# Two-layer adaptive-norm transformer trunk with forgetting and sparse attention

A Trainium2 kernel in raw Bass, and a series of changes to it. Each change is traced through the code, then its result is given.

The kernel runs the phase `pre` and then two layers, each a list of phases from `nsaa` to `down`; the items of these phases are main matmul steps (`M`), modulation tiles (`A`, `P`) and compression weights (`W`). The sync queue streams weights into the four-slot `raw` ring; the scalar and vector queues split those of main steps and evacuate PSUM banks 0 to 3, which the tensor queue fills. Between main steps the vector queue accumulates modulation chunks in `acc`, the tensor queue sums them over partitions into `ps[:, 7, 0:4]` in `ada_total`, and `ada_out` adds the bias and writes four `mod` columns. Bank 7 also takes half of the transposed values of `prelude` step 10 and the attention products. Counting semaphores such as `ada_used`, `ada_sum`, `mod_ready`, `o_done` and `w_used` order the queues, with affine counts inside register loops.

## The inputs

The reference program's inputs, by name, type and shape:

~~~text
x: float32 [1, 256, 2048]
c: float32 [1, 2048]
attn_norm_g: float32 [2, 2048]
ffn_norm_g: float32 [2, 2048]
w_ada: float32 [2, 2048, 12288]
b_ada: float32 [2, 12288]
w_in: float32 [2, 2048, 5664]
b_fgate: float32 [2, 8]
cmp_pos_k: float32 [2, 32, 128]
cmp_pos_v: float32 [2, 32, 128]
w_cmp1_k: float32 [2, 4096, 128]
w_cmp2_k: float32 [2, 128, 128]
w_cmp1_v: float32 [2, 4096, 128]
w_cmp2_v: float32 [2, 128, 128]
w_out: float32 [2, 2048, 2048]
w_up: float32 [2, 2048, 11264]
conv_w: float32 [2, 3, 11264]
conv_b: float32 [2, 11264]
w_down: float32 [2, 5632, 2048]
final_norm_g: float32 [2048]
~~~

## The kernel

This version passes the check below. Parts that the changes do not touch are left out, as marked.

~~~python
from contextlib import ExitStack
import numpy as np
import concourse.bass as bass
from concourse import mybir
ALU = mybir.AluOpType
ACT = mybir.ActivationFunctionType
AX = mybir.AxisListType
F32 = mybir.dt.float32
F32R = mybir.dt.float32r
P = 128
D = 2048
T = 256
TB = T // P
KT = D // P
DEPTH = 2
HD = 128
FOX = 8
NSA = 8
KV = 2
GROUP = NSA // KV
FF = 5632
FT = FF // P
D_IN = 3 * FOX * HD + FOX + NSA * HD + 6 * KV * HD + 3 * NSA
NG0 = D_IN - 3 * NSA
FF0 = 3 * FOX * HD
CB, CS = 32, 16
NC = (T - CB) // CS + 1
SCALE = 1.0 / float(np.sqrt(HD))
ROOT = float(np.sqrt(HD))
EPS = 1e-6
NEG = -1e30
TINY = 1e-30
ZQ, ZK, ZV = 0, FOX, 2 * FOX
ZNQ = 3 * FOX
ZKC, ZVC, ZKS, ZVS, ZKW, ZVW = (ZNQ + NSA + KV * n for n in range(6))
ZT = ZNQ + NSA + 6 * KV
SLOTS = 4
ASLOTS = 4
HSLOTS = 2
BANKS = 4
CHUNKS = 6 * D // 512
HIDDEN = (2, 4, 6, 7)
V_GA, V_GF = 0, KT
V_CW = 2 * KT
V_CB = V_CW + 2 * FT * 3
V_BF = V_CB + 2 * FT
V_L = V_BF + FOX
V_FIN = DEPTH * V_L
V_C = V_FIN + KT
V_BA = V_C + KT
V_N = V_BA + DEPTH * 6 * KT
M_SHA, M_SCA, M_GA, M_SHF, M_SCF, M_GF = (KT * n for n in range(6))
C_ID = 0
C_NEG = C_ID + P
C_TRI = C_NEG + P
C_COS = C_TRI + TB * T
C_SIN = C_COS + T
C_CNEG = C_SIN + T
C_C01 = C_CNEG + TB * 16
C_SEL = C_C01 + TB * 16
C_N = C_SEL + FOX
# ... lines 62 to 74 left out
    ang = (t.astype(np.float32)[:, None] * inv[None, :]).astype(np.float32).T
    c[:, C_COS:C_COS + T] = np.concatenate([np.cos(ang), np.cos(ang)])
    c[:half, C_SIN:C_SIN + T] = np.sin(ang)
    c[half:, C_SIN:C_SIN + T] = -np.sin(ang)
    for h in range(FOX):
        c[h, C_SEL + h] = 1.0
        c[32 + h, C_SEL + h] = 1.0
    return c
def tiles_of_ada(items):
    return sum({"A": 1, "P": 3}.get(x[0], 0) for x in items)
class Phase:
    def __init__(self, name, layer, iters, items, groups=0, ktiles=(), first_group=0, after=None, first_chunk=0):
        self.name, self.layer, self.iters, self.items = name, layer, iters, items
        self.groups, self.ktiles, self.first_group = groups, ktiles, first_group
        self.first_chunk = first_chunk
        self.after, self.hands_on = after, False
        if after:
            after.hands_on = True
        self.m_per = sum(x[0] == "M" for x in items)
        self.b_per = sum(x[0] == "A" for x in items)
        self.r_per = len(items) - self.b_per
        self.a_per = tiles_of_ada(items)
        self.chunks = self.b_per // KT + sum(x[0] == "P" for x in items) // (KT // 4)
def weave(groups, steps, adas=()):
    out, a = [], 0
    for n in range(groups * steps):
        out.append(("M", n // steps, n % steps))
        for _ in range(adas[n % len(adas)] if adas else 0):
            out.append(("A", a // KT, a % KT))
            a += 1
    return out
def plan():
    four = (4, 4, 4, 4)
    down = (4,) * 8 + (3,) * 4
    one = (2, 5, 5, 4)
    heads = (2, 6, 3, 5)
    half = (1, 2, 2, 2, 2, 3, 2, 2)
    ph, chunk = [], 0
    def add(name, layer, iters, items, **k):
        nonlocal chunk
        x = Phase(name, layer, iters, items, first_chunk=chunk, **k)
        chunk += x.chunks * iters
        ph.append(x)
        return x
    for l in range(DEPTH):
        if l == 0:
            add("pre", l, 8, [("P", 0, r) for r in range(KT // 4)])
        nsaa = add("nsaa", l, 3, weave(1, 4, () if l else one), groups=1, ktiles=four)
        items = weave(2, 4, () if l else one)
        for n in range(3, -1, -1):
            s = HIDDEN[n]
            at = items.index(("M", s // 4, s % 4)) + 1
            items.insert(at, ("W", 0, n))
        nsab = add("nsab", l, 1, items, groups=2, ktiles=four, first_group=3, after=nsaa)
        foxa = add("foxa", l, 1, weave(2, 4, half), groups=2, ktiles=four, after=nsab)
        add("foxb", l, 4, weave(1, 4, heads), groups=1, ktiles=four, first_group=2, after=foxa)
        add("outn", l, 2, weave(2, 2), groups=2, ktiles=(4, 4))
        add("outf", l, 2, weave(2, 2, () if l else (3, 5, 3, 5)), groups=2, ktiles=(4, 4))
        up = add("up", l, 11, weave(2, 4, () if l else (1, 2, 2, 3, 1, 2, 2, 3)), groups=2, ktiles=four)
        add("down", l, 4, weave(1, 12, (0, 1, 1, 2, 1, 2, 2, 2, 2, 2, 1, 0) if l
            else (1, 3, 3, 3, 3, 3, 2, 3, 3, 3, 3, 2)), groups=1, ktiles=down,
            after=up)
    assert chunk == DEPTH * CHUNKS
    s = m = a = b = g = r = 0
    kinds = []
    for x in ph:
        x.s0, x.m0, x.a0, x.b0, x.g0, x.r0 = s, m, a, b, g, r
        assert s % SLOTS == 0 and x.r_per % SLOTS == 0 and x.b_per % ASLOTS == 0
        assert m % HSLOTS == 0 and x.m_per % HSLOTS == 0
        kinds += [y[0] for y in x.items if y[0] != "A"] * x.iters
        s += x.r_per * x.iters
        r += BANKS * x.iters * x.groups * (x.name in ("outf", "down"))
        m += x.m_per * x.iters
        a += x.a_per * x.iters
        b += x.b_per * x.iters
        g += x.groups * x.iters
    return ph, kinds
def repeat(eng, start, end, body):
    if end - start == 1:
        body(start)
    elif end > start:
        with eng.Fori(start, end) as i:
            body(i)
class Chain:
    def __init__(self, eng, sem):
        self.eng, self.sem, self.base, self.k, self.i, self.per = eng, sem, 0, 0, None, 0
# ... lines 161 to 165 left out
    def loop(self, start, end, per, body):
        self.base, self.k = self.base + self.k, 0
        def one(i):
            self.i, self.per, self.k = i, per, 0
            self.base -= start * per
            body(i)
            self.base += start * per
            assert self.k == per, (self.k, per)
        repeat(self.eng, start, end, one)
        self.i, self.k = None, 0
        self.base += per * (end - start)
def trunk(nc, xT, par, pos, consts, w_ada, w_in, w_cmp1_k, w_cmp1_v, w_cmp2_k, w_cmp2_v,
# ... lines 178 to 186 left out
    def phase(name, l):
        return next(x for x in phases if x.name == name and x.layer == l)
    with ExitStack() as ctx:
# ... lines 190 to 196 left out
        def end_of(offset, shape):
            return offset + (int(np.prod(shape[1:])) * 4 + 31) // 32 * 32
# ... lines 199 to 270 left out
        ps = ctx.enter_context(nc.psum_tensor("ps", [P, 8, 512], F32))
        sem = {}
        def S(name):
            if name not in sem:
                sem[name] = ctx.enter_context(nc.semaphore(name))
            return sem[name]
# ... lines 277 to 304 left out
        def modc(l, tile):
            return mod[:, l * 6 * KT + tile:l * 6 * KT + tile + 1]
        def flat(tile):
            return tile.rearrange("p o t -> p (o t)")
        def rows(w, k0, kn):
            return w[k0 * P:(k0 + kn) * P, :].rearrange("(k p) n -> p k n", p=P)
        def tiles_out(x, i=None):
            n = x.iters if i is None else i
            return n * (4 * x.groups) + (BANKS + 4 * x.g0)
        def n_of(l, n):
            return (NSA + FOX) * l + n
        block = ctx.enter_context(nc.Block())
        @block.sync
        def _(sp):
            def slot_wait(s, i, x):
                if s < SLOTS:
                    return
                who, counts = {"M": (w_used, nm), "W": (w1_used, nw), "P": (pre_used, na)}[kinds[s - SLOTS]]
                c1 = counts[s - SLOTS + 1]
                if isinstance(i, int):
                    sp.wait_ge(who, c1)
                else:
                    c2 = counts[s - SLOTS + x.r_per + 1]
                    sp.wait_ge(who, (i - 1) * (c2 - c1) + c1)
            def source(x, i, item):
                kind, g, q = item
                l = x.layer
                if kind == "W":
                    w = (w_cmp1_k, w_cmp1_v)[q // 2][l]
                    return w[(q % 2) * 16 * P:(q % 2 + 1) * 16 * P, :].rearrange("(j p) n -> p j n", p=P)
                if kind == "P":
                    return rows(w_ada, 4 * q, 4)[:, :, bass.ds(i * 512, 512)]
                k0, kn = sum(x.ktiles[:q]), x.ktiles[q]
                if x.name in ("foxa", "foxb"):
                    return rows(w_in[l], k0, kn)[:, :, bass.ds(i * (512 * x.groups) + (x.first_group + g) * 512, 512)]
                if x.name in ("nsaa", "nsab"):
                    return rows(w_in[l], k0, kn)[:, :, bass.ds(i * 512 + ((x.first_group + g) * 512 + FF0 + FOX), 512)]
                if x.name in ("outn", "outf"):
                    return rows(w_out[l], k0 + (FOX if x.name == "outn" else 0), kn)[
                        :, :, bass.ds(i * (512 * x.groups) + g * 512, 512)]
                if x.name == "down":
                    return rows(w_down[l], k0, kn)[:, :, bass.ds(i * 512, 512)]
                return [rows(w_up[l], k0, kn)[:, :, bass.ds(i * 512 + (g * 256 + v * FF), 256)] for v in range(2)]
            def stream(x, i):
                for posn, item in enumerate(y for y in x.items if y[0] != "A"):
# ... lines 350 to 360 left out
                    for d_, s_ in parts:
                        sp.dma_start(d_, s_).then_inc(full[slot], 16)
            sp.dma_start(par_sb[:], par).then_inc(par_loaded, 16)
            sp.dma_start(x_sb[:], xT).then_inc(x_loaded, 16)
            for x in phases:
                if not x.r_per:
                    continue
                stream(x, 0)
                if x.name == "nsaa":
                    l = x.layer
                    if l:
                        sp.wait_ge(x_done, 2 * l)
                    sp.dma_start(c_sb[:], consts).then_inc(ext_loaded, 16)
                    sp.dma_start(w2[:, 0, :], w_cmp2_k[l]).then_inc(ext_loaded, 16)
                    sp.dma_start(w2[:, 1, :], w_cmp2_v[l]).then_inc(ext_loaded, 16)
                    sp.dma_start(pos_sb[:], pos[l]).then_inc(ext_loaded, 16)
                    sp.dma_start(wx[:, :, 0:FOX], rows(w_in[l], 0, KT)[:, :, FF0:FF0 + FOX]).then_inc(ext_loaded, 16)
                    sp.dma_start(wx[:, :, FOX:32], rows(w_in[l], 0, KT)[:, :, NG0:D_IN]).then_inc(ext_loaded, 16)
                repeat(sp, 1, x.iters, lambda i, x=x: stream(x, i))
            for q in range(4):
                sp.wait_ge(hh_ready, 4 * (2 * DEPTH) + q + 1)
                sp.dma_start(out[:, 4 * q:4 * q + 4, :], nrm[:, 4 * q:4 * q + 4, :]).then_inc(stored, 16)
            sp.wait_ge(stored, 64)
        EXT = 6 * 16
        def ring_pos(x, posn):
            return sum(y[0] != "A" for y in x.items[:posn])
        def arrived(eng, x, i, posn):
            per, n = x.r_per // SLOTS, ring_pos(x, posn)
            eng.wait_ge(full[n % SLOTS], i * (32 * per) + 32 * (x.s0 // SLOTS + n // SLOTS + 1))
        def k_end(x, q):
            return sum(x.ktiles[:q + 1])
        def early_steps(x):
            if x.name not in ("nsaa", "outn", "outf", "up"):
                return []
            return [n for n, y in enumerate(x.items) if y[0] == "M"][:HSLOTS]
        def m_pos(x, posn):
            return sum(y[0] == "M" for y in x.items[:posn])
        def m_index(x, i, posn):
            return i * x.m_per + (x.m0 + sum(y[0] == "M" for y in x.items[:posn]))
        def a_index(x, i, posn):
            return i * x.a_per + (x.a0 + tiles_of_ada(x.items[:posn]))
        @block.tensor
        def _(pe):
            pe.wait_ge(ones_ready, 1)
            pe.wait_ge(cact_ready, 1)
            def main_step(x, i, posn):
# ... lines 407 to 410 left out
                if x.name == "outn":
                    pe.wait_ge(o_done, n_of(x.layer, NSA - 1 + q))
                elif x.name == "outf":
                    pe.wait_ge(o_done, n_of(x.layer, NSA + k_end(x, q)))
                if x.name in ("nsaa", "up"):
                    pe.wait_ge(h_ready, 4 * (2 * x.layer + (x.name == "up")) + q + 1)
                if x.name == "down":
                    pe.wait_ge(act_ready, 1 + FT // 2 * x.layer + (sum(x.ktiles[:q + 1]) + 1) // 2)
                first, last = q == 0, q == len(x.ktiles) - 1
                k0, kn = sum(x.ktiles[:q]), x.ktiles[q]
                rhs = {"down": actb, "outn": ob}.get(x.name, hb)
                for b in range(BANKS):
# ... lines 423 to 429 left out
                                       start=False, stop=last and k == kn - 1)
                    if last and b < BANKS - 1:
                        mm.then_inc(bank_full, 1)
                mm.then_inc(w_used, 1)
            def ada_total(x, i, posn, start=True):
                pe.wait_ge(ada_used, a_index(x, i, posn))
                if x.name == "foxa" and m_pos(x, posn) > 3:
                    pe.wait_ge(vsw_ready, x.layer + 1)
                elif x.name == "foxb" and not (isinstance(i, int) and i == 0):
                    pe.wait_ge(o_done, i * 2 + n_of(x.layer, 0))
                for b in range(4):
                    mm = pe.matmul(ps[:, 7, b:b + 1], acc[:, b * P:(b + 1) * P], ones[:, 0:1], start=start, stop=start)
                if not start:
                    mm = pe.matmul(ps[:, 7, 0:4], ones[:], zeros[:], start=False, stop=True)
                mm.then_inc(ada_sum, 1)
            def ada_half(x, i, posn):
                r = x.items[posn][2]
                arrived(pe, x, i, posn)
                if r == 0:
                    if not (isinstance(i, int) and i == 0):
                        pe.wait_ge(mod_ready, i * x.chunks)
                    pe.matmul(ps[:, 7, 0:4], ones[:], zeros[:], start=True, stop=False)
                for b in range(4):
                    if b == 3:
                        pe.wait_ge(ada_used, a_index(x, i, posn + 1))
                    mm = pe.matmul(ps[:, 7, b:b + 1], raw[:, ring_pos(x, posn) % SLOTS, 3, b * P:(b + 1) * P],
                                   cact[:, 4 * r + 3:4 * r + 4], start=False, stop=False)
                mm.then_inc(pre_used, 1)
            def chunk_ends(x, posn):
                for n in range(posn + 1, len(x.items)):
                    if x.items[n][0] == "M":
                        return None
                    if x.items[n][0] == "A" and x.items[n][2] == KT - 1:
                        return n + 1
                return None
            def run(x, after_step=None):
                def body(i):
                    for posn, item in enumerate(x.items):
                        if item[0] == "M":
                            main_step(x, i, posn)
                            end = chunk_ends(x, posn)
                            if end:
                                ada_total(x, i, end)
                            if after_step:
                                after_step(i, m_pos(x, posn))
                        elif item[0] == "P":
                            ada_half(x, i, posn)
                            if item[2] == KT // 4 - 1:
                                ada_total(x, i, posn + 1, start=False)
                if after_step or x.name == "pre":
                    body(0)
                    repeat(pe, 1, x.iters, body)
                else:
                    repeat(pe, 0, x.iters, body)
            def norm(n):
                if n:
                    pe.wait_ge(sq_added, BANKS + KT * n)
                else:
                    pe.wait_ge(ss_ready, 1)
                pe.matmul(ps[:, 5, 0:T], ones[:], ssum[:], start=True, stop=True).then_inc(ssb_ready, 1)
            ident = c_sb[:, C_ID:C_ID + P]
            neg = c_sb[:, C_NEG:C_NEG + P]
            def prelude(l, step):
# ... lines 493 to 503 left out
                if step in HIDDEN:
# ... lines 505 to 512 left out
                    for j in range(16):
                        w = raw[:, ring_pos(x, posn) % SLOTS].rearrange("p k (j n) -> p (k j) n", n=P)[:, j, :]
                        mm = pe.matmul(ps[:, 4, 0:KV * NC], w, xb[:, kind, half * 16 + j, :],
                                       start=half == 0 and j == 0, stop=half == 1 and j == 15)
                    mm.then_inc(w1_used, 1)
                if step == 4:
                    pe.wait_ge(lf_ready, l + 1)
                    for tb in range(TB):
                        mm = pe.matmul(ps[0:FOX, 5, P:P + T], lf[:, tb, :],
                                       c_sb[:, C_TRI + tb * T:C_TRI + (tb + 1) * T],
                                       start=tb == 0, stop=tb == TB - 1)
                    mm.then_inc(cum_ready, 1)
                if step == 9:
                    compressed(l, 1)
                if step == 10:
                    pe.wait_ge(bank_free, tiles_out(phase("nsab", l)))
                    pe.wait_ge(mod_ready, phase("foxa", l).first_chunk + phase("foxa", l).chunks - 1)
                    for n, tile in enumerate((ZVS, ZVW)):
                        for g in range(KV):
                            for tb in range(TB):
                                dst = ps[:, 6 + n, (g * TB + tb) * P:(g * TB + tb + 1) * P]
                                mm = pe.transpose(dst, z[:, tile + g, tb * P:(tb + 1) * P], ident)
                    mm.then_inc(vsw_t, 1)
            def compressed(l, kind):
                pe.wait_ge(gel_ready, 2 * l + kind + 1)
                if kind == 0:
                    pe.wait_ge(bias_ready, l + 1)
                    mm = pe.matmul(ps[:, 5, 0:KV * NC], w2[:, 0, :], gel[:], start=True, stop=True)
                else:
                    pe.wait_ge(cmpc_ready, 2 * l + 1)
                    for g in range(KV):
                        mm = pe.matmul(ps[0:NC, 5, g * P:(g + 1) * P], gel[:, g * NC:(g + 1) * NC],
                                       w2[:, 1, :], start=True, stop=True)
                mm.then_inc(cmp_ready, 1)
# ... lines 547 to 558 left out
            def nsa_scores(l, i, j):
# ... lines 560 to 564 left out
                else:
                    pe.wait_ge(p_ready, n + n_of(l, 0))
                pe.wait_ge(stage_ready, n + (NSA * l + 1))
                for tb in range(TB):
# ... lines 569 to 572 left out
            def turn_cs(l, i, j):
                n = i * 2 + j
                pe.wait_ge(pn_ready, n + n_of(l, 1))
                if l or not (isinstance(n, int) and n == 0):
                    pe.wait_ge(ptc_ready, n * 2 + 24 * l)
# ... lines 578 to 585 left out
                for m in range(3):
                    mm = pe.transpose(ps[:, 4, (m + 1) * P:(m + 2) * P], pr[:, j, 1, m * P:(m + 1) * P], ident)
                mm.then_inc(pt_ready, 1)
            def nsa_values(l, i, j):
                n = i * 2 + j
                pe.wait_ge(ptc_ready, n * 2 + (24 * l + 2))
                if l or not (isinstance(n, int) and n == 0):
                    pe.wait_ge(o_done, n + n_of(l, 0))
                x = phase("foxb", l)
                if j == 0:
                    pe.wait_ge(mod_ready, i * x.chunks + (x.first_chunk + x.chunks))
                pe.matmul(ps[:, 7, 0:T], vc[0:NC, j, :], ptc[0:NC, :], start=True, stop=False)
                for u in range(2):
                    v, t = vsw[:, u, j], pt[:, u]
                    pe.matmul(ps[:, 7, P:T], v[:, 1, :], t[:, T:3 * P], start=False, stop=False)
                    mm = pe.matmul(ps[:, 7, 0:T], v[:, 0, :], t[:, 0:T], start=False, stop=u == 1)
                mm.then_inc(pv_ready, 1)
            def nsa_heads(l, i, step):
                later = not (isinstance(i, int) and i == 0)
                if step == 0:
# ... lines 606 to 618 left out
            def fox_scores(l, h):
                pe.wait_ge(r_ready, FOX * l + h + 1)
                pe.wait_ge(p_ready, n_of(l, NSA + max(h - 1, 0)))
                pe.transpose(ps[:, 5 + h % 2, 3 * P:4 * P], z[:, ZV + h, 0:P], ident)
                scores(5 + h % 2, z[:, ZQ + h, :], z[:, ZK + h, :], h, Lb, Rb[:, h % 2, :]).then_inc(s_ready, 1)
            def fox_turn(l, h):
                pe.wait_ge(pn_ready, n_of(l, NSA + h + 1))
                pe.wait_ge(ptc_ready, 24 * l + 2 * NSA + h)
                pe.transpose(ps[:, 4, 0:P], z[:, ZV + h, P:T], ident)
# ... lines 628 to 630 left out
            def fox_values(l, h):
                pe.wait_ge(ptc_ready, 24 * l + 2 * NSA + h + 1)
                pe.wait_ge(o_done, n_of(l, NSA + h))
                t = pt[:, h % 2]
                pe.matmul(ps[:, 7, 0:P], vf0[:, h % 4, :], t[:, 0:P], start=True, stop=True)
                pe.matmul(ps[:, 7, P:T], vf0[:, h % 4, :], t[:, P:T], start=True, stop=False)
                pe.matmul(ps[:, 7, P:T], vf1[:, h % 2, :], t[:, T:3 * P], start=False, stop=True).then_inc(pv_ready, 1)
            def fox_heads(l, step):
                for lag, part in ((3, fox_values), (2, fox_turn), (0, fox_scores)):
                    if 0 <= step - lag < FOX:
                        part(l, step - lag)
# ... lines 642 to 663 left out
        def _(act):
            own = Chain(act, act_own)
            act.wait_ge(par_loaded, 16)
            act.activation(cact[:], par_sb[:, V_C:V_C + KT], ACT.Silu).then_inc(cact_ready, 1)
            def split_hi(x, i, posn):
                slot, m = ring_pos(x, posn) % SLOTS, m_pos(x, posn)
                kn = x.ktiles[x.items[posn][2]]
                arrived(act, x, i, posn)
                if not (isinstance(i, int) and i == 0 and x.m0 + m < HSLOTS):
                    act.wait_ge(w_used, i * x.m_per + (x.m0 + m - HSLOTS + 1))
                act.activation(whi[:, m % HSLOTS, 0:kn, :], raw[:, slot, 0:kn, :], ACT.Copy)\
                   .then_inc(hi_ready, 1)
            def early(x):
                for posn in early_steps(x):
                    split_hi(x, 0, posn)
            def full_bank(x, i, g, b):
                if b < BANKS - 1:
                    act.wait_ge(bank_full, i * (3 * x.groups) + (3 * (x.g0 + g) + b + 1))
                else:
                    act.wait_ge(w_used, i * x.m_per + (x.m0 + (g + 1) * (x.m_per // x.groups)))
            def out_plain(x, i, g, stage):
                squares = x.name in ("outf", "down")
# ... lines 686 to 698 left out
            def conv_col(l, tile, n):
                return par_sb[:, bass.ds(tile * 3 + (l * V_L + V_CW + n), 1)]
            def out_conv(x, i, g, stage):
                l = x.layer
                G = i * x.groups + g
# ... lines 704 to 724 left out
            def evac(x, i, g, stage):
                (out_conv if x.name == "up" else out_plain)(x, i, g, stage)
            def run(x, beside=None):
                def body(i, first):
                    for posn, item in enumerate(x.items):
                        if item[0] == "M":
                            if not (first and posn in early_steps(x)):
                                split_hi(x, i, posn)
                            _, g, q = item
                            if q < 4 and g:
                                evac(x, i, g - 1, q)
                            elif q < 4 and not first:
                                evac(x, i - 1, x.groups - 1, q)
                            elif q < 4 and x.after:
                                evac(x.after, x.after.iters - 1, x.after.groups - 1, q)
                            if beside:
                                beside(i, m_pos(x, posn))
                if x.m_per:
                    body(0, True)
                    repeat(act, 1, x.iters, lambda i: body(i, False))
                    if not x.hands_on:
                        for stage in range(4):
                            evac(x, x.iters - 1, x.groups - 1, stage)
            def norm(n):
                final = n == 2 * DEPTH
                l = n // 2
                if n == 0:
                    act.wait_ge(x_loaded, 16)
                    act.activation(nrm[:], x_sb[:], ACT.Square).then_inc(xsq_ready, 1)
                act.wait_ge(var_ready, n + 1)
                act.activation(rstd[:], var[:], ACT.Sqrt).then_inc(root_ready, 1)
                shift = M_SHF if n % 2 else M_SHA
                if not final:
                    act.wait_ge(acol_ready, n + 1)
                for q in range(4):
                    act.wait_ge(t_ready, 4 * n + q + 1)
                    for k in range(4 * q, 4 * q + 4):
                        if final:
                            a = act.activation(nrm[:, k, :], nrm[:, k, :], ACT.Copy, scale=par_sb[:, V_FIN + k:V_FIN + k + 1])
                        else:
                            a = act.activation(nrm[:, k, :], nrm[:, k, :], ACT.Identity, bias=modc(l, shift + k),
                                               scale=acol[:, k:k + 1])
                    a.then_inc(hh_ready, 1)
                    if not final:
                        act.wait_ge(hh_ready, 4 * n + q + 1)
                        act.activation(hb[:, 4 * q:4 * q + 4, 0:T], nrm[:, 4 * q:4 * q + 4, :], ACT.Copy)\
                           .then_inc(hhi_ready, 1)
                    if n == 0 and q == 0:
                        early(phase("nsaa", 0))
            def prelude(l, step):
# ... lines 775 to 783 left out
                elif step in (6, 9):
                    kind = int(step == 9)
                    act.wait_ge(w1_used, 4 * l + 2 * kind + 2)
                    if kind:
                        act.wait_ge(cmp_ready, 2 * l + 1)
# ... lines 789 to 794 left out
            def stage(l, i, j):
                act.activation(qn[:, j, :], flat(z[:, bass.ds(i + (ZNQ + GROUP * j), 1), :]), ACT.Copy)\
                   .then_inc(stage_ready, 1)
            def nsa_exp(l, i, j):
                act.wait_ge(nb_ready, i * 2 + n_of(l, j + 1))
                act.activation(sc[:, :, 0:NC], sc[:, :, 0:NC], ACT.Exp, scale=SCALE)
                for u in (1, 2):
# ... lines 802 to 806 left out
            def copy_cs(l, i, j):
                act.wait_ge(pt_ready, i * 4 + (24 * l + 2 * j + 1))
                act.activation(ptc[:], ps[:, 4, 0:TB * P], ACT.Copy)
                act.activation(pt[:, 0, 0:T], ps[:, 4, T:2 * T], ACT.Copy).then_inc(ptc_ready, 1)
            def copy_sw(l, i, j):
                act.wait_ge(pt_ready, i * 4 + (24 * l + 2 * j + 2))
                act.activation(pt[:].rearrange("p u n -> p (u n)")[:, T:6 * P], ps[:, 4, :], ACT.Copy)\
                   .then_inc(ptc_ready, 1)
            def nsa_high(l, i, j):
                act.wait_ge(pv_ready, i * 2 + n_of(l, j + 1))
                act.activation(flat(ob[:, bass.ds(i + GROUP * j, 1), 0:T]), ps[:, 7, 0:T], ACT.Copy)\
                   .then_inc(ohi_ready, 1)
# ... lines 819 to 841 left out
            def fox_exp(l, h):
                act.wait_ge(nb_ready, n_of(l, NSA + h + 1))
                p, bank = h % 2, 5 + h % 2
                act.activation(vf0[:, h % 4, :], ps[:, bank, 3 * P:4 * P], ACT.Copy)
# ... lines 846 to 849 left out
            def fox_copy(l, h):
                act.wait_ge(pt_ready, 24 * l + 2 * NSA + h + 1)
                act.activation(vf1[:, h % 2, :], ps[:, 4, 0:P], ACT.Copy)
                act.activation(pt[:, h % 2, :], ps[:, 4, P:4 * P], ACT.Copy).then_inc(ptc_ready, 1)
            def fox_high(l, h):
                act.wait_ge(pv_ready, n_of(l, NSA + h + 1))
                act.activation(hb[:, h, 0:T], ps[:, 7, 0:T], ACT.Copy).then_inc(ohi_ready, 1)
            def fox_heads(l, step):
                for lag, part in ((4, fox_copy), (2, fox_exp), (5, fox_high)):
                    if 0 <= step - lag < FOX:
                        part(l, step - lag)
# ... lines 861 to 882 left out
        def _(dve):
# ... lines 884 to 897 left out
            def early(x):
                for posn in early_steps(x):
                    split_lo(x, 0, posn)
            def ada_step(x, i, posn):
                kind, _, kt = x.items[posn]
                if kind == "A":
                    n = sum(y[0] == "A" for y in x.items[:posn])
                    slot, per = n % ASLOTS, x.b_per // ASLOTS
                    dve.wait_ge(ada_full[slot], i * (16 * per) + 16 * (x.b0 // ASLOTS + n // ASLOTS + 1))
                    tiles = [(kt, ada_raw[:, slot, :])]
                else:
                    arrived(dve, x, i, posn)
                    tiles = [(4 * kt + k, raw[:, ring_pos(x, posn) % SLOTS, k, :]) for k in range(3)]
                for n, (k, tile) in enumerate(tiles):
                    c = cact[:, k:k + 1]
                    if k == 0:
                        a = dve.tensor_scalar(acc[:], tile, c, None, ALU.mult)
                    else:
                        dve.wait_ge(ada_used, a_index(x, i, posn) + n)
                        a = dve.scalar_tensor_tensor(out=acc[:], in0=tile, scalar=c, in1=acc[:],
                                                     op0=ALU.mult, op1=ALU.add)
                    a.then_inc(ada_used, 1)
            def ada_out(x, i, c):
                first = x.first_chunk + c
                dve.wait_ge(ada_sum, i * x.chunks + (first + 1))
                col = i * (4 * x.chunks) + first * 4
                dve.tensor_tensor(mod[:, bass.ds(col, 4)], ps[:, 7, 0:4],
                                  par_sb[:, bass.ds(col + V_BA, 4)], ALU.add).then_inc(mod_ready, 1)
                dve.wait_ge(mod_ready, i * x.chunks + (first + 1))
            def out_plain(x, i, g, stage):
                l = x.layer
                if stage == 0:
                    for b in range(BANKS):
# ... lines 931 to 937 left out
                        else:
# ... lines 939 to 941 left out
                            dve.scalar_tensor_tensor(out=xt, in0=evb[:, b, :], scalar=gate_, in1=xt,
                                                     op0=ALU.mult, op1=ALU.add).then_inc(bank_free, 1)
                elif stage == 1 and x.name in ("outf", "down"):
                    for b in range(BANKS):
                        n = i * (BANKS * x.groups) + (x.r0 + BANKS * g + b + 1)
                        dve.wait_ge(sq_ready, n)
                        dve.wait_ge(sq_added, n + (BANKS - 1))
                        dve.tensor_tensor(ssum[:], ssum[:], evb[:, b, :], ALU.add).then_inc(sq_added, 1)
            def conv_col(l, tile, n):
                return par_sb[:, bass.ds(tile * 3 + (l * V_L + V_CW + n), 1)]
            def out_conv(x, i, g, stage):
                l = x.layer
                G = i * x.groups + g
                n0 = l * (FT // 2)
                if stage == 0:
                    for b in range(BANKS):
                        n = i * (4 * x.groups) + (4 * (x.g0 + g) + b + 1)
                        dve.wait_ge(half_out, n)
                        u = ub[:, b, 2:T + 2]
                        dve.tensor_tensor(u, ps[:, b, 0:T], u, ALU.add).then_inc(bank_free, 1)
                elif stage == 1:
                    for tap in (1, 0):
# ... lines 964 to 977 left out
                    dve.tensor_tensor(yb[:, 0:2, :], yb[:, 0:2, :], yb[:, 2:4, :], ALU.mult).then_inc(prod_done, 1)
                else:
                    dve.wait_ge(acthi, G * 1 + (n0 + 1))
                    hi = actb[:, bass.ds(G * 2, 2), 0:T]
                    dve.tensor_tensor(actb[:, bass.ds(G * 2, 2), T:2 * T], yb[:, 0:2, :], hi.bitcast(F32), ALU.subtract)\
                       .then_inc(act_ready, 1)
            def evac(x, i, g, stage):
                (out_conv if x.name == "up" else out_plain)(x, i, g, stage)
            def run(x, beside=None, waits=0):
                ends_late = x.m_per and x.chunks and x.items[-1][0] == "A"
                def body(i, first):
                    pending = None if first or not ends_late else (x, i - 1, x.chunks - 1)
                    if first and late:
                        pending = late.pop()
                    step = None
                    for posn, item in enumerate(x.items):
                        if item[0] == "M":
                            if beside and step is not None:
                                beside(i, step, True)
                            step = m_pos(x, posn)
                            if not (first and posn in early_steps(x)):
                                split_lo(x, i, posn)
                            _, g, q = item
                            if q < 4 and g:
                                evac(x, i, g - 1, q)
                            elif q < 4 and not first:
                                evac(x, i - 1, x.groups - 1, q)
                            elif q < 4 and x.after:
                                evac(x.after, x.after.iters - 1, x.after.groups - 1, q)
                            if first and g == 0 and q == len(x.ktiles) - 1 and x.name in ("outf", "down"):
                                own(dve.memset(ssum[:], 0.0))
                            if pending:
                                ada_out(*pending)
                                pending = None
                            if beside:
                                beside(i, step, False)
                        elif item[0] == "A":
                            ada_step(x, i, posn)
                            if item[2] == KT - 1:
                                pending = (x, i, item[1])
                        elif item[0] == "P":
                            ada_step(x, i, posn)
                            if item[2] == KT // 4 - 1:
                                ada_out(x, i, 0)
                    if beside:
                        beside(i, step, True)
                    assert pending is None or ends_late or not x.m_per
                if not x.m_per:
                    repeat(dve, 0, x.iters, lambda i: body(i, True))
                    return
                body(0, True)
                per = waits + (BANKS * x.groups if x.name in ("outn", "outf", "down") else 0)
                per += x.groups * (x.name == "up")
                own.loop(1, x.iters, per, lambda i: body(i, False))
                if ends_late:
                    late.append((x, x.iters - 1, x.chunks - 1))
                if not x.hands_on:
                    for stage in range(4):
                        evac(x, x.iters - 1, x.groups - 1, stage)
                    flush()
            late = []
            def flush():
                if late:
                    ada_out(*late.pop())
            def norm(n):
                final = n == 2 * DEPTH
                if n == 0:
                    dve.wait_ge(xsq_ready, 1)
                    dve.tensor_reduce(ssum[:], nrm[:].rearrange("p k t -> p t k"), AX.X, ALU.add).then_inc(ss_ready, 1)
                else:
                    column_scale(n)
                dve.wait_ge(ssb_ready, n + 1)
                dve.tensor_scalar(var[:], ps[:, 5, 0:T], 1.0 / D, EPS, ALU.mult, ALU.add).then_inc(var_ready, 1)
                dve.wait_ge(root_ready, n + 1)
                own(dve.reciprocal(rstd[:], rstd[:]))
                for q in range(4):
                    dve.tensor_tensor(nrm[:, 4 * q:4 * q + 4, :], x_sb[:, 4 * q:4 * q + 4, :],
                                      rstd[:].unsqueeze(1).broadcast_to([P, 4, T]), ALU.mult).then_inc(t_ready, 1)
                    if n and not final and q:
                        low(n, q - 1)
                if n == 0:
                    run(phase("pre", 0))
                    column_scale(0)
                    low(n, 0)
                    early(phase("nsaa", 0))
                    low(n, 1)
                    low(n, 2)
                if not final:
                    low(n, 3)
            def column_scale(n):
# ... lines 1068 to 1072 left out
                dve.scalar_tensor_tensor(out=acol[:], in0=mod[:, l * 6 * KT + scl:l * 6 * KT + scl + KT], scalar=1.0,
                                         in1=par_sb[:, l * V_L + gain:l * V_L + gain + KT],
                                         op0=ALU.add, op1=ALU.mult).then_inc(acol_ready, 1)
            def low(n, q):
                dve.wait_ge(hhi_ready, 4 * n + q + 1)
# ... lines 1078 to 1099 left out
            c01 = c_sb[:, C_C01:C_C01 + 32].rearrange("p (t n) -> p t n", t=TB)[:, :, 0:NC]
            def prelude(l, step, after):
                if after:
                    return
                if step == 0:
                    dve.wait_ge(xhi_ready, l + 1)
                    dve.tensor_tensor(wxlo[:], wx[:], wxhi[:].bitcast(F32), ALU.subtract).then_inc(xlo_ready, 1)
                    dve.wait_ge(bank_free, tiles_out(phase("nsaa", l)))
                    rope(ZKC, KV)
                elif step == 1:
# ... lines 1110 to 1135 left out
                elif step == 10:
                    dve.wait_ge(bank_free, tiles_out(phase("nsab", l)))
                    rope(ZKS, KV)
                elif step == 11:
# ... lines 1140 to 1147 left out
            def nsa_top(l, i, j):
                dve.wait_ge(s_ready, i * 2 + n_of(l, j + 1))
                s = ps[:, 5, T + P:T + P + 32].rearrange("p (t n) -> p t n", t=TB)[:, :, 0:NC]
                own(dve.tensor_tensor(sc[:, :, 0:NC], s, cneg, ALU.add))
# ... lines 1152 to 1159 left out
            def nsa_scale(l, i, j):
                dve.wait_ge(p_ready, i * 2 + n_of(l, j + 1))
                own(dve.tensor_tensor(sc[:, :, 0:NC], sc[:, :, 0:NC], c01, ALU.mult))
                own(dve.tensor_reduce(rs[:, 0, :], sc[:, :, 0:NC], AX.X, ALU.add))
# ... lines 1164 to 1175 left out
            def nsa_low(l, i, j):
                dve.wait_ge(ohi_ready, i * 2 + n_of(l, j + 1))
                tile = bass.ds(i + GROUP * j, 1)
                dve.tensor_tensor(flat(ob[:, tile, T:2 * T]), ps[:, 7, 0:T], flat(ob[:, tile, 0:T]).bitcast(F32),
                                  ALU.subtract).then_inc(o_done, 1)
            def nsa_heads(l, i, step, after):
                later = not (isinstance(i, int) and i == 0)
# ... lines 1183 to 1209 left out
            def fox_low(l, h):
                dve.wait_ge(ohi_ready, n_of(l, NSA + h + 1))
                dve.tensor_tensor(hb[:, h, T:2 * T], ps[:, 7, 0:T], hb[:, h, 0:T].bitcast(F32), ALU.subtract)\
                   .then_inc(o_done, 1)
# ... lines 1214 to 1257 left out
                def body(i):
                    for n in range(x.b_per):
                        one(i, n)
# ... lines 1261 to 1263 left out
            def loads(l, *names):
                for name in names:
                    load_ada(phase(name, l))
# ... lines 1267 to 1274 left out
_OUT = (P, KT, T)
def kernel(**inputs):
# ... lines 1277 to 1281 left out
    def cols(a, *tail):
        a = a.reshape((a.shape[0], -1, P) + tail)
        return _np.moveaxis(a, 2, 0)
    def per_layer(a):
        return a.reshape(P, DEPTH, -1)
# ... lines 1287 to 1307 left out
    args = [nc.dram_tensor(k, v.shape, _mybir.dt.from_np(v.dtype), kind="ExternalInput").ap()
            for k, v in arrays.items()]
    args.append(nc.dram_tensor("out_T", _OUT, _mybir.dt.float32, kind="ExternalOutput").ap())
# ... lines 1311 to 1315 left out
~~~

## The check

Each version is built for the chip and then run in the instruction-level simulator with its race detector on. The run must end, and the outputs must be finite and agree with the reference within bounds. A version can fail by a data race (a PSUM bank conflict among them), a semaphore race, a deadlock, NaN or inf, wrong values, a read of memory that it has not written, or a refusal by the build. The simulator fills memory that was never written with NaN and refuses most reads of bytes that still belong to an earlier tile.

## Change 1, to the kernel above

This one passes the check and is taken as given; some later changes start from it.

~~~diff
--- before.py
+++ after.py
@@ -106,9 +106,9 @@
 def plan():
     four = (4, 4, 4, 4)
     down = (4,) * 8 + (3,) * 4
-    one = (2, 5, 5, 4)
-    heads = (2, 6, 3, 5)
-    half = (1, 2, 2, 2, 2, 3, 2, 2)
+    one = (5, 6, 5, 0)
+    even = (4,)
+    half = (2, 3, 3, 2, 2, 2, 2, 0)
     ph, chunk = [], 0
     def add(name, layer, iters, items, **k):
         nonlocal chunk
@@ -127,12 +127,11 @@
             items.insert(at, ("W", 0, n))
         nsab = add("nsab", l, 1, items, groups=2, ktiles=four, first_group=3, after=nsaa)
         foxa = add("foxa", l, 1, weave(2, 4, half), groups=2, ktiles=four, after=nsab)
-        add("foxb", l, 4, weave(1, 4, heads), groups=1, ktiles=four, first_group=2, after=foxa)
+        add("foxb", l, 4, weave(1, 4, one), groups=1, ktiles=four, first_group=2, after=foxa)
         add("outn", l, 2, weave(2, 2), groups=2, ktiles=(4, 4))
-        add("outf", l, 2, weave(2, 2, () if l else (3, 5, 3, 5)), groups=2, ktiles=(4, 4))
-        up = add("up", l, 11, weave(2, 4, () if l else (1, 2, 2, 3, 1, 2, 2, 3)), groups=2, ktiles=four)
-        add("down", l, 4, weave(1, 12, (0, 1, 1, 2, 1, 2, 2, 2, 2, 2, 1, 0) if l
-            else (1, 3, 3, 3, 3, 3, 2, 3, 3, 3, 3, 2)), groups=1, ktiles=down,
+        add("outf", l, 2, weave(2, 2, () if l else even), groups=2, ktiles=(4, 4))
+        up = add("up", l, 11, weave(2, 4, () if l else (3, 2, 2, 3, 2, 2, 2, 0)), groups=2, ktiles=four)
+        add("down", l, 4, weave(1, 12, (2, 1, 1, 2, 1, 1, 2, 1, 2, 1, 2, 0) if l else (3, 3, 3, 3, 2, 2)), groups=1, ktiles=down,
             after=up)
     assert chunk == DEPTH * CHUNKS
     s = m = a = b = g = r = 0
@@ -436,7 +435,7 @@
                 if x.name == "foxa" and m_pos(x, posn) > 3:
                     pe.wait_ge(vsw_ready, x.layer + 1)
                 elif x.name == "foxb" and not (isinstance(i, int) and i == 0):
-                    pe.wait_ge(o_done, i * 2 + n_of(x.layer, 0))
+                    pe.wait_ge(o_done, i * 2 + n_of(x.layer, -1))
                 for b in range(4):
                     mm = pe.matmul(ps[:, 7, b:b + 1], acc[:, b * P:(b + 1) * P], ones[:, 0:1], start=start, stop=start)
                 if not start:
@@ -592,8 +591,9 @@
                 if l or not (isinstance(n, int) and n == 0):
                     pe.wait_ge(o_done, n + n_of(l, 0))
                 x = phase("foxb", l)
-                if j == 0:
-                    pe.wait_ge(mod_ready, i * x.chunks + (x.first_chunk + x.chunks))
+                if j == 1:
+                    pe.wait_ge(mod_ready, i * x.chunks + (x.first_chunk + 2 * x.chunks) if not isinstance(i, int)
+                               else x.first_chunk + min(i + 2, x.iters) * x.chunks)
                 pe.matmul(ps[:, 7, 0:T], vc[0:NC, j, :], ptc[0:NC, :], start=True, stop=False)
                 for u in range(2):
                     v, t = vsw[:, u, j], pt[:, u]
@@ -984,12 +984,8 @@
             def evac(x, i, g, stage):
                 (out_conv if x.name == "up" else out_plain)(x, i, g, stage)
             def run(x, beside=None, waits=0):
-                ends_late = x.m_per and x.chunks and x.items[-1][0] == "A"
                 def body(i, first):
-                    pending = None if first or not ends_late else (x, i - 1, x.chunks - 1)
-                    if first and late:
-                        pending = late.pop()
-                    step = None
+                    pending = step = None
                     for posn, item in enumerate(x.items):
                         if item[0] == "M":
                             if beside and step is not None:
@@ -1007,21 +1003,22 @@
                             if first and g == 0 and q == len(x.ktiles) - 1 and x.name in ("outf", "down"):
                                 own(dve.memset(ssum[:], 0.0))
                             if pending:
-                                ada_out(*pending)
+                                ada_out(x, *pending)
                                 pending = None
                             if beside:
                                 beside(i, step, False)
                         elif item[0] == "A":
                             ada_step(x, i, posn)
                             if item[2] == KT - 1:
-                                pending = (x, i, item[1])
+                                pending = (i, item[1])
                         elif item[0] == "P":
                             ada_step(x, i, posn)
                             if item[2] == KT // 4 - 1:
                                 ada_out(x, i, 0)
                     if beside:
                         beside(i, step, True)
-                    assert pending is None or ends_late or not x.m_per
+                    if x.m_per and pending:
+                        ada_out(x, *pending)
                 if not x.m_per:
                     repeat(dve, 0, x.iters, lambda i: body(i, True))
                     return
@@ -1029,16 +1026,9 @@
                 per = waits + (BANKS * x.groups if x.name in ("outn", "outf", "down") else 0)
                 per += x.groups * (x.name == "up")
                 own.loop(1, x.iters, per, lambda i: body(i, False))
-                if ends_late:
-                    late.append((x, x.iters - 1, x.chunks - 1))
                 if not x.hands_on:
                     for stage in range(4):
                         evac(x, x.iters - 1, x.groups - 1, stage)
-                    flush()
-            late = []
-            def flush():
-                if late:
-                    ada_out(*late.pop())
             def norm(n):
                 final = n == 2 * DEPTH
                 if n == 0:
~~~

## Change 2, to the kernel above

~~~diff
--- before.py
+++ after.py
@@ -131,7 +131,7 @@
         add("outn", l, 2, weave(2, 2), groups=2, ktiles=(4, 4))
         add("outf", l, 2, weave(2, 2, () if l else (3, 5, 3, 5)), groups=2, ktiles=(4, 4))
         up = add("up", l, 11, weave(2, 4, () if l else (1, 2, 2, 3, 1, 2, 2, 3)), groups=2, ktiles=four)
-        add("down", l, 4, weave(1, 12, (0, 1, 1, 2, 1, 2, 2, 2, 2, 2, 1, 0) if l
+        add("down", l, 4, weave(1, 12, (0, 1, 1, 2, 1, 2, 1, 2, 1, 2, 1, 2) if l
             else (1, 3, 3, 3, 3, 3, 2, 3, 3, 3, 3, 2)), groups=1, ktiles=down,
             after=up)
     assert chunk == DEPTH * CHUNKS
~~~

The change redistributes the sixteen ada tiles of the second layer's `down` over its twelve steps, with two now following the last step. Two things are to be checked: whether `ada_out` has written the `mod` gate columns before `out_plain` reads them for the same iteration, and whether each sum carried through `pending` and `late` leaves `ps[:, 7, 0:4]` before the next `ada_total` writes it.

Layer 1's `down` holds chunks 44 to 47, so `ada_out` of iteration `i` writes four `mod` columns from 176 + 4i. Those are the layer's `M_GF` columns (96 + 80) for the four banks that the same iteration produces. The tuple's final 2 makes the last item an `A`, so `ends_late` is true and iteration 0 ends with its chunk still pending. In iteration 1 the first `M` item calls `evac(x, i - 1, x.groups - 1, q)` and only afterwards reaches `ada_out(*pending)`. Stage 0 of `out_plain` thus multiplies by `gate_` from columns 176 to 179, which only chunk 44 fills and which nothing has written yet.

The carried `ada_out` precedes the `A` items of its iteration and ends in a wait on `mod_ready`. The next `ada_total` waits until `ada_used` counts all 16 of those tiles, so `ps[:, 7, 0:4]` is read in time. After the loop `flush()` also follows the closing `evac` calls, another late write, for columns 188 to 191. Iteration 1 comes first, and there the vector queue reads unwritten `mod` bytes.

Verdict: it reads memory that it has not written, or goes out of bounds.

Result: the version read memory that it had not written, or went out of bounds.

~~~text
RuntimeError: Attempt to read data for sbuf tensor mod_55 (id: 12) accessed memory that's uninitialized
~~~

## Change 3, on top of change 1

~~~diff
--- before.py
+++ after.py
@@ -119,8 +119,8 @@
     for l in range(DEPTH):
         if l == 0:
             add("pre", l, 8, [("P", 0, r) for r in range(KT // 4)])
-        nsaa = add("nsaa", l, 3, weave(1, 4, () if l else one), groups=1, ktiles=four)
-        items = weave(2, 4, () if l else one)
+        nsaa = add("nsaa", l, 3, weave(1, 4, () if l else even), groups=1, ktiles=four)
+        items = weave(2, 4, () if l else even)
         for n in range(3, -1, -1):
             s = HIDDEN[n]
             at = items.index(("M", s // 4, s % 4)) + 1
~~~

The change spreads the first layer's `nsaa` and `nsab` ada tiles evenly, four after every main step, the last included. Two things are to be checked: whether the vector queue's `prelude` waits can be met while the tensor queue waits for `ada_used` in `ada_total`, and whether every `ada_out` reads `ps[:, 7, 0:4]` before the tensor queue next writes those columns.

With `even`, `nsab`'s two chunks end after main steps 3 and 7. The vector body calls `beside(i, step, False)` at an `M` item before the tiles behind it, and the tensor body runs `main_step`, `ada_total`, `after_step` in that order. So `prelude` 3 and 7 on the vector queue must need nothing from `after_step` 3 or 7. The kernel above weaves `(2, 5, 5, 4)`, which also puts four tiles after each of steps 3 and 7. Its queues meet these calls in this order and could not end if either call needed the blocked step. The closing `ada_out` waits on an `ada_sum` whose tiles were all issued earlier in the body.

A chunk that ends a body is now read at `if x.m_per and pending:`, and `nsab`'s first at step 4. Each `ada_out` waits for its own `mod_ready` before the vector queue issues the next tile, and the next `ada_total` waits for `ada_used` through 16 more tiles. Before the step 10 transposes, `mod_ready` must reach 13, which is 8 + 3 + 2 chunks, all of `nsab` included. No sum is overwritten unread.

Verdict: it passes the check.

Result: the version passed the check.

## Change 4, on top of change 1

This one passes the check and is taken as given; later changes start from it.

~~~diff
--- before.py
+++ after.py
@@ -81,7 +81,7 @@
         c[32 + h, C_SEL + h] = 1.0
     return c
 def tiles_of_ada(items):
-    return sum({"A": 1, "P": 3}.get(x[0], 0) for x in items)
+    return sum({"A": 1, "P": 2}.get(x[0], 0) for x in items)
 class Phase:
     def __init__(self, name, layer, iters, items, groups=0, ktiles=(), first_group=0, after=None, first_chunk=0):
         self.name, self.layer, self.iters, self.items = name, layer, iters, items
@@ -107,7 +107,6 @@
     four = (4, 4, 4, 4)
     down = (4,) * 8 + (3,) * 4
     one = (5, 6, 5, 0)
-    even = (4,)
     half = (2, 3, 3, 2, 2, 2, 2, 0)
     ph, chunk = [], 0
     def add(name, layer, iters, items, **k):
@@ -119,19 +118,19 @@
     for l in range(DEPTH):
         if l == 0:
             add("pre", l, 8, [("P", 0, r) for r in range(KT // 4)])
-        nsaa = add("nsaa", l, 3, weave(1, 4, () if l else one), groups=1, ktiles=four)
-        items = weave(2, 4, () if l else one)
+        nsaa = add("nsaa", l, 3, weave(1, 4, one), groups=1, ktiles=four)
+        items = weave(2, 4, one)
         for n in range(3, -1, -1):
             s = HIDDEN[n]
             at = items.index(("M", s // 4, s % 4)) + 1
             items.insert(at, ("W", 0, n))
         nsab = add("nsab", l, 1, items, groups=2, ktiles=four, first_group=3, after=nsaa)
-        foxa = add("foxa", l, 1, weave(2, 4, half), groups=2, ktiles=four, after=nsab)
+        foxa = add("foxa", l, 1, weave(2, 4, one if l else half), groups=2, ktiles=four, after=nsab)
         add("foxb", l, 4, weave(1, 4, one), groups=1, ktiles=four, first_group=2, after=foxa)
         add("outn", l, 2, weave(2, 2), groups=2, ktiles=(4, 4))
-        add("outf", l, 2, weave(2, 2, () if l else even), groups=2, ktiles=(4, 4))
+        add("outf", l, 2, weave(2, 2, one), groups=2, ktiles=(4, 4))
         up = add("up", l, 11, weave(2, 4, () if l else (3, 2, 2, 3, 2, 2, 2, 0)), groups=2, ktiles=four)
-        add("down", l, 4, weave(1, 12, (2, 1, 1, 2, 1, 1, 2, 1, 2, 1, 2, 0) if l else (3, 3, 3, 3, 2, 2)), groups=1, ktiles=down,
+        add("down", l, 4, weave(1, 12, () if l else (2, 1, 1, 2, 1, 1, 2, 1, 2, 1, 2, 0)), groups=1, ktiles=down,
             after=up)
     assert chunk == DEPTH * CHUNKS
     s = m = a = b = g = r = 0
@@ -448,11 +447,12 @@
                     if not (isinstance(i, int) and i == 0):
                         pe.wait_ge(mod_ready, i * x.chunks)
                     pe.matmul(ps[:, 7, 0:4], ones[:], zeros[:], start=True, stop=False)
-                for b in range(4):
-                    if b == 3:
+                for k in (2, 3):
+                    if k == 3:
                         pe.wait_ge(ada_used, a_index(x, i, posn + 1))
-                    mm = pe.matmul(ps[:, 7, b:b + 1], raw[:, ring_pos(x, posn) % SLOTS, 3, b * P:(b + 1) * P],
-                                   cact[:, 4 * r + 3:4 * r + 4], start=False, stop=False)
+                    for b in range(4):
+                        mm = pe.matmul(ps[:, 7, b:b + 1], raw[:, ring_pos(x, posn) % SLOTS, k, b * P:(b + 1) * P],
+                                       cact[:, 4 * r + k:4 * r + k + 1], start=False, stop=False)
                 mm.then_inc(pre_used, 1)
             def chunk_ends(x, posn):
                 for n in range(posn + 1, len(x.items)):
@@ -907,7 +907,7 @@
                     tiles = [(kt, ada_raw[:, slot, :])]
                 else:
                     arrived(dve, x, i, posn)
-                    tiles = [(4 * kt + k, raw[:, ring_pos(x, posn) % SLOTS, k, :]) for k in range(3)]
+                    tiles = [(4 * kt + k, raw[:, ring_pos(x, posn) % SLOTS, k, :]) for k in range(2)]
                 for n, (k, tile) in enumerate(tiles):
                     c = cact[:, k:k + 1]
                     if k == 0:
~~~

## Change 5, on top of change 4

~~~diff
--- before.py
+++ after.py
@@ -591,9 +591,8 @@
                 if l or not (isinstance(n, int) and n == 0):
                     pe.wait_ge(o_done, n + n_of(l, 0))
                 x = phase("foxb", l)
-                if j == 1:
-                    pe.wait_ge(mod_ready, i * x.chunks + (x.first_chunk + 2 * x.chunks) if not isinstance(i, int)
-                               else x.first_chunk + min(i + 2, x.iters) * x.chunks)
+                if j == 0:
+                    pe.wait_ge(mod_ready, i * x.chunks + (x.first_chunk + x.chunks))
                 pe.matmul(ps[:, 7, 0:T], vc[0:NC, j, :], ptc[0:NC, :], start=True, stop=False)
                 for u in range(2):
                     v, t = vsw[:, u, j], pt[:, u]
~~~

The change puts the `mod_ready` wait of `nsa_values` on head `j == 0`, counting the chunks through iteration `i`, in place of the wait on `j == 1`. Two things are to be checked: whether `ada_out` has read `ps[:, 7, 0:4]` before the `j == 1` product writes that bank, and whether the `j == 0` count covers every sum that `ada_total` has placed there by then.

`one` ends each `foxb` chunk after the third main step, where `ada_total` of iteration `i` waits for `o_done` at 2i - 1 above the layer's base, then writes `ps[:, 7, 0:4]`. The `j == 1` product of iteration i - 1 waits for the same `o_done` count, 2(i - 1) + 1. In the version it starts from, that product also waits for `mod_ready` at `first_chunk` + i + 1, which only `ada_out` of iteration `i` supplies. On the tensor queue, where matmuls start in program order, it therefore stands behind that `ada_total`. Now its own waits are `ptc_ready`, raised by the scalar queue's copies, and `o_done`, already met before the sum was issued. Neither counts the vector queue's read.

The `j == 0` product of iteration `i` waits for `first_chunk` + i + 1, which does cover that sum. But it also needs `o_done` at 2i, so the `j == 1` product of i - 1 has already been written and consumed by then. The guard comes one product late: `nsa_values` writes `ps[:, 7, 0:T]` while `ada_out` may still be reading bank 7 on the same 128 partitions, a PSUM bank collision.

Verdict: it fails with a data race.

Result: the version failed with a data race.

~~~text
PsumBankConflict: PSUM bank conflict (core 0): PE WRITE(ps) and the earlier DVE READ(ps) both use PSUM bank 7, partitions 0-31, and nothing orders them: the earlier instruction is DVE instruction #399 and engine PE is only synchronized with DVE instructions through #397. Two engines may not access one 2048-byte PSUM bank within the same 32-partition quadrant at the same time, reads included and whether or not their bytes overlap (here partitions 0-127 on DVE and 0-127 on PE): the bank is one single-ported RAM per partition and the hardware does not arbitrate. On trn2 the NEFF runs to completion and NRT reports TRAINIUM_NC_ERROR_TYPE_PSUM_COLLISION (NRT_EXEC_COMPLETED_WITH_ERR, code 1004), a colliding read can return corrupted data and a colliding Activation or DVE write is mostly dropped; measured for every pairing of a PE write, an Activation read or write and a DVE read or write in one block, clean across quadrants and across banks. Order the two with a semaphore wait, or put them on different banks. (neuron-cc's scheduler fences such pairs, in a pass concourse does not run; Tile serializes the accesses to each PSUM bank.)
[cut]
~~~
